# A change to a kernel

A Trainium2 kernel in raw Bass. Each change is traced through the code before it is run; then its result is given, and at the end why.

## The inputs

From the reference program:

~~~python
D_MODEL = 1024
BATCH = 1
SEQ = 1024
DEPTH = 2
DEC_BATCH = 8
DEC_SEQ = 4
PAST_LEN = 4096
PAGE_SIZE = 128
N_MIXERS = 2
N_ATTN_LAYERS = (DEPTH + 1) // 2
N_SSM_LAYERS = DEPTH // 2
N_HEADS = 8
Q_LORA = 384
KV_LORA = 256
QK_NOPE = 64
QK_ROPE = 32
QK_HEAD = QK_NOPE + QK_ROPE
V_HEAD = 64
ROPE_THETA = 10000.0
Q_BLOCK = 128
D_SSM = D_MODEL
SSM_GROUP = 16
N_GROUPS = D_SSM // SSM_GROUP
SSM_STATE = 64
DT_MIN = 0.001
DT_MAX = 0.1
D_FF = 2816
CONV_W = 3
NORM_EPS = 1e-6
kernel_name = 'mla_s5_convffn_hybrid_step'
~~~

The reference program's inputs, by name, type and shape:

~~~text
x_prompt: float32 [1, 1024, 1024]
x_sample: float32 [8, 4, 1024]
cache_ckv: float32 [1, 320, 128, 256]
cache_kpe: float32 [1, 320, 128, 32]
state_ssm_re: float32 [1, 8, 64, 64]
state_ssm_im: float32 [1, 8, 64, 64]
state_conv: float32 [2, 8, 2, 5632]
page_table: int32 [8, 32]
attn_norm: float32 [1, 1024]
attn_w_in: float32 [1, 1024, 672]
attn_q_lat_norm: float32 [1, 384]
attn_w_q_up: float32 [1, 384, 768]
attn_kv_lat_norm: float32 [1, 256]
attn_w_kv_up: float32 [1, 256, 1024]
attn_q_norm: float32 [1, 96]
attn_k_norm: float32 [1, 96]
attn_w_out: float32 [1, 512, 1024]
ssm_norm: float32 [1, 1024]
ssm_w_in: float32 [1, 1024, 1024]
ssm_log_dt: float32 [1, 64, 64]
ssm_a_re: float32 [1, 64, 64]
ssm_a_im: float32 [1, 64, 64]
ssm_b_re: float32 [1, 64, 64, 16]
ssm_b_im: float32 [1, 64, 64, 16]
ssm_c_re: float32 [1, 64, 16, 64]
ssm_c_im: float32 [1, 64, 16, 64]
ssm_d: float32 [1, 1024]
ssm_w_out: float32 [1, 1024, 2048]
ffn_norm: float32 [2, 1024]
ffn_w_up: float32 [2, 1024, 5632]
ffn_conv_w: float32 [2, 3, 5632]
ffn_conv_b: float32 [2, 5632]
ffn_w_down: float32 [2, 2816, 1024]
~~~

## The kernel

This version passes the check below. Parts that the changes do not touch are left out, as marked.

~~~python
import itertools
import math
from contextlib import ExitStack
import numpy as np
import concourse.bass as bass
from concourse import mybir
F32 = mybir.dt.float32
F32R = mybir.dt.float32r
I32 = mybir.dt.int32
ACT = mybir.ActivationFunctionType
ALU = mybir.AluOpType
AXX = mybir.AxisListType.X
P = 128
DM, KT = 1024, 8
TP, NSEQ, NDEC = 1024, 8, 4
# ... lines 16 to 20 left out
H, QL, KVL, NOPE, ROPE, VH = 8, 384, 256, 64, 32, 64
QKH = NOPE + ROPE
PROJ = QL + KVL + ROPE
SCALE = float(QKH) ** -0.5
PAST, PAGE = 4096, 128
NPAGE = PAST // PAGE
# ... lines 27 to 42 left out
def project(nc, io, resid, consts, keep):
    ident = consts["ident"]
    qT, kT, v_all, qT_s, kT_s, c_new = (keep[n] for n in ("qT", "kT", "v_all", "qT_s", "kT_s", "c_new"))
    with ExitStack() as ctx:
        def sb(name, shape, dt=F32):
            return ctx.enter_context(nc.sbuf_tensor("pj_" + name, shape, dt))
        def ps(name, shape):
            return ctx.enter_context(nc.psum_tensor("pj_" + name, shape, F32))
        def sem(name):
            return ctx.enter_context(nc.semaphore("pj_" + name))
# ... lines 53 to 57 left out
        g_kv = sb("g_kv", [P, KVL])
# ... lines 59 to 70 left out
        spare = keep["o_all"][:, :, :].rearrange("p b n -> p (b n)")[:, -(QL + KVL + 2 * H * ROPE):]
        lat = spare[:, 0:QL + KVL]
        rtmp = spare[:, QL + KVL:].rearrange("p (a h r) -> p a h r", a=2, h=H)
        turn = ps("turn", [P, 8, P])
        pj = ps("pj", [P, 2, 512])
        pq = ps("pq", [P, 2, 512])
        pkv = ps("pkv", [P, 2, 512])
# ... lines 78 to 121 left out
        def _(sp):
# ... lines 123 to 139 left out
            sp.dma_start(g_kv[:, :], io["attn_kv_lat_norm"].to_broadcast([P, KVL])).then_inc(wts_in, 16)
# ... lines 141 to 179 left out
        def _(pe):
            def turn_x(b):
# ... lines 182 to 185 left out
                for k in range(KT):
                    mm = nc.tensor.transpose(turn[:, k, 0:n], xb[0:n, k * P:(k + 1) * P], ident[0:n, 0:n])
# ... lines 188 to 200 left out
            def turn_latents(b, later):
# ... lines 202 to 205 left out
                for k in range(5):
                    mm = nc.tensor.transpose(turn[:, k, 0:n], lat[0:n, k * P:(k + 1) * P], ident[0:n, 0:n])
# ... lines 208 to 229 left out
            def turn_heads(b, first, done):
                n = rows_of(b)
                for h in range(H):
                    mm = nc.tensor.transpose(turn[0:QKH, h, 0:n], qk[0:n, first + h, :], ident[0:n, 0:n])
                mm.then_inc(done, 1)
            def turn_key_weights():
                heads = w_kv[:, :, :].rearrange("p k (h d) -> p k h d", h=H)
                pe.wait_ge(pj_kept, NB)
                for k, bank in enumerate((pj, pq)):
                    if k == 1:
                        pe.wait_ge(qk_kept, NB)
                    for h in range(H):
                        mm = nc.tensor.transpose(bank[0:NOPE, h // 4, (h % 4) * P:(h % 4 + 1) * P], heads[:, k, h, 0:NOPE], ident[:, :])
# ... lines 243 to 271 left out
        def _(act):
# ... lines 273 to 299 left out
            def latent_squares(b):
# ... lines 301 to 305 left out
                nc.scalar.activation(junk[0:n, QL:QL + KVL], proj[0:n, QL:QL + KVL], ACT.Square, scale=float(KVL) ** -0.5,
# ... lines 307 to 365 left out
        def _(dve):
# ... lines 367 to 382 left out
            def norm_latents(b):
# ... lines 384 to 392 left out
                nc.vector.scalar_tensor_tensor(out=lat[0:n, QL:], in0=proj[0:n, QL:QL + KVL], scalar=stat[0:n, 11:12],
                                               in1=g_kv[0:n, :], op0=ALU.mult, op1=ALU.mult)
                raw = proj[0:n, QL + KVL:]
# ... lines 396 to 403 left out
                if n == TS:
                    nc.vector.tensor_copy(c_new[:, 0:KVL], lat[0:n, QL:])
# ... lines 406 to 461 left out
def make_constants(nc, ctx):
    ident = ctx.enter_context(nc.sbuf_tensor("ident", [P, P], F32))
    ones = ctx.enter_context(nc.sbuf_tensor("ones", [P, P], F32))
    cleared = ctx.enter_context(nc.semaphore("consts_cleared"))
    with nc.Block() as block:
        @block.gpsimd
        def _(pool):
            nc.gpsimd.memset(ident[:, :], 0.0).then_inc(cleared, 1)
            nc.gpsimd.memset(ones[:, :], 1.0)
            pool.wait_ge(cleared, 1)
            nc.gpsimd.affine_select(out=ident[:, :], in_=ident[:, :], compare_op=ALU.not_equal, fill=1.0,
                                    base=0, pattern=[[-1, P]], channel_multiplier=1)
    return {"ident": ident, "ones": ones}
# ... lines 475 to 487 left out
LD, AR, AI, DT, MAG, TH, N1, R, HALF, SN, SH, LR1, DEN, CR, CI, X1, X2, CO = range(18)
MUL, ADD, SUB = ALU.mult, ALU.add, ALU.subtract
# ... lines 490 to 520 left out
class Preparation:
    def __init__(self, nc, sb, sem, consts, early, bank):
        self.nc, self.consts, self.early, self.bank = nc, consts, early, bank
# ... lines 524 to 547 left out
    def on_tensor(self, pe):
        nc, ident = self.nc, self.consts["ident"]
        for n in range(3):
            mm = nc.tensor.transpose(self.bank[:, 0, n * NPR:(n + 1) * NPR], self.early.natural[:, n, :], ident[0:NPR, 0:NPR])
        mm.then_inc(self.turned, 1)
        for n in range(2):
            for y in range(2):
                mm = nc.tensor.transpose(self.bank[:, 0, 512 + (2 * n + y) * P:512 + (2 * n + y + 1) * P], self.early.s_nat[:, n, y, :], ident[:, :])
        mm.then_inc(self.turned, 1)
        for n in range(2):
            for y in range(PK):
                mm = nc.tensor.transpose(self.bank[:, 1, (n * PK + y) * P:(n * PK + y + 1) * P], self.early.c_nat[:, n, y, :], ident[:, :])
# ... lines 560 to 574 left out
    def functions(self, act):
# ... lines 576 to 579 left out
        nc.scalar.activation(v[:, SH, :], v[:, HALF, :], ACT.Sin).then_inc(self.funcs_done, 1)
# ... lines 581 to 597 left out
    def arguments(self, pool):
# ... lines 599 to 611 left out
        self.nc.gpsimd.tensor_scalar(c(HALF), c(R), 0.5, None, MUL).then_inc(self.args_done, 1)
# ... lines 613 to 696 left out
def attend_prompt(nc, io, consts, keep, o_all, prep_dram):
    ident, qT, kT, v_all = consts["ident"], keep["qT"], keep["kT"], keep["v_all"]
    NQ = TP // P
    NPROBS = 4
    with ExitStack() as ctx:
        def sb(name, shape, dt=F32):
            return ctx.enter_context(nc.sbuf_tensor("pa_" + name, shape, dt))
        def sem(name):
            return ctx.enter_context(nc.semaphore("pa_" + name))
# ... lines 706 to 730 left out
        KK = KVL // P
        groups = [[(j, min(4, i + 1 - j)) for j in range(0, i + 1, 4)] for i in range(NQ)]
        before = [sum(len(g) for g in groups[:i]) for i in range(NQ)]
# ... lines 734 to 764 left out
        def _(pe):
# ... lines 766 to 776 left out
            def turns(h, i):
                n = h * NQ + i
                pe.wait_ge(p_done, n + 1)
                for x, (j, m) in enumerate(groups[i]):
# ... lines 781 to 783 left out
                    for y in range(m):
                        mm = nc.tensor.transpose(turn[:, (before[i] + x) % 2, y, :], probs[:, i % NPROBS, (j + y) * P:(j + y + 1) * P],
                                                 ident[:, :])
                    mm.then_inc(p_turned, 1)
            def values(h, i):
                n = h * NQ + i
                if isinstance(n, int) and n == 1:
                    pe.wait_ge(qc_kept, KK)
# ... lines 792 to 805 left out
            def head(h, half, first):
                for i in range(NQ):
                    score(h, half, i)
                    if first and i < KK:
# ... lines 810 to 826 left out
        def _(dve):
# ... lines 828 to 855 left out
            def keep_cached_queries():
                dve.wait_ge(qc_done, KK)
                for k in range(KK):
                    nc.vector.tensor_copy(qc[:, k, :, :].rearrange("p b (h t) -> p b h t", h=H),
                                          out[:, 1, k * H * TS:(k + 1) * H * TS].rearrange("p (h b t) -> p b h t", h=H, b=NSEQ)).then_inc(qc_kept, 1)
            def head(h, first):
                for i in range(NQ):
                    row_top(h, i)
                    if first and i == KK - 1:
# ... lines 865 to 894 left out
                for x, (j, m) in enumerate(groups[i]):
                    if (before[i] + x) % 2 == 1:
                        act.wait_ge(p_turned, h * GT + before[i] + x + 1)
                        if x == 0 and (not isinstance(n, int) or n >= 2):
                            act.wait_ge(o_done, n - 1)
                        act.wait_ge(pt_kept, h * GT + before[i] + x)
                        nc.scalar.activation(probsT[:, i % 2, j:j + m, :], turn[:, 1, 0:m, :], ACT.Copy).then_inc(pt_kept, 1)
            def head(h, first):
                for i in range(NQ):
                    exponentials(h, i)
                    if i > 1 or not first:
                        keep_probsT(*back(h, i, 2))
            prep.keep(act)
            head(0, True)
            prep.functions(act)
            head(1, False)
            with act.Fori(1, H // 2) as hp:
                head(hp * 2, False)
                head(hp * 2 + 1, False)
            keep_probsT(H - 1, NQ - 2)
            keep_probsT(H - 1, NQ - 1)
def attend_cache(nc, io, consts, keep, o_new, w_out):
    ident, ones = consts["ident"], consts["ones"]
    qT_s, kT_s, c_new = keep["qT_s"], keep["kT_s"], keep["c_new"]
    QC = H * NDEC
    KK = KVL // P
    GP = 4
    EP = (NPAGE + 1) // 3
    NG = NPAGE // GP
    RG = 4
    NS = P // QC
    HALF = H * NOPE // 2
    with ExitStack() as ctx:
        def sb(name, shape, dt=F32):
            return ctx.enter_context(nc.sbuf_tensor("ca_" + name, shape, dt))
        def ps(name, shape):
            return ctx.enter_context(nc.psum_tensor("ca_" + name, shape, F32))
        def sem(name):
            return ctx.enter_context(nc.semaphore("ca_" + name))
        table = keep["table"]
        w_kv = keep["w_kv"][:, :, :].rearrange("p k (h d) -> p k h d", h=H)
        wa_hi = sb("wa_hi", [P, KK, HALF], F32R)
        wa_lo = sb("wa_lo", [P, KK, HALF], F32R)
        wb_hi = sb("wb_hi", [P, 2, KK, HALF + QC], F32R)
        wb_lo = sb("wb_lo", [P, 2, KK, HALF + QC], F32R)
        shared = sb("shared", [P, H * KVL])
        probs = shared[:, 0:(NPAGE + 1) * QC].rearrange("p (n c) -> p n c", c=QC)
        qc = keep["qc"]
        qc_hi = sb("qc_hi", [P, KK, NSEQ, QC], F32R)
        q_rope = sb("q_rope", [P, NSEQ, QC])
        q_rep = sb("q_rep", [P, NSEQ, QC])
        q_diag = keep["raw"][:, :].rearrange("p (b y c) -> p b y c", b=NSEQ, y=GP)
        mask = sb("mask", [TS, NSEQ, NDEC])
        s_new = sb("s_new", [TS, NSEQ, H, NDEC])
        cache = sb("cache", [P, 2, NPAGE, KVL + 1])
# ... lines 950 to 957 stand in the diff
        rms = sb("rms", [P, 3, 2, GP, H])
        eps = sb("eps", [P, 1])
        tops = sb("tops", [P, NG + 1, QC])
        scores = sb("scores", [P, 2, NPAGE + 1, QC])
        top = sb("top", [P, QC])
        top_row = sb("top_row", [QC, 1])
        top_diag = sb("top_diag", [QC, QC])
        inv_mass = sb("inv_mass", [P, 1])
        part = sb("part", [P, KVL + 1])
        mean_cT = keep["inv"][:, 0:KK * H * TS].rearrange("p (k h b t) -> p k h b t", k=KK, h=H, b=NSEQ)
        gather = sb("gather", [P, NS, QC])
        tc = ps("tc", [P, 2, 512])
        kn = ps("kn", [P, 2, 2, 512])
        rope_bank = ps("rope_bank", [P, 512])
        tk, sr = rope_bank[:, 0:P], rope_bank[:, P:2 * P]
        misc = ps("misc", [P, 512])
        w_out_in = sem("w_out_in")
        ones_set = sem("ones_set")
        mask_made = sem("mask_made")
        rope_put = sem("rope_put")
        rope_rep = sem("rope_rep")
        wk_split = sem("wk_split")
        qc_kept = sem("qc_kept")
        ready = sem("ready")
        new_done = sem("new_done")
        page_in = [sem(f"page_in{g}") for g in range(RG)]
        c_turned = sem("c_turned")
        ch_done = sem("ch_done")
        cl_done = sem("cl_done")
        kn_done = sem("kn_done")
        sq_done = sem("sq_done")
        ss_done = sem("ss_done")
        pages_free = sem("pages_free")
        page_done = sem("page_done")
        kpe_turned = sem("kpe_turned")
        kpeT_kept = sem("kpeT_kept")
        kpe_sqd = sem("kpe_sqd")
        kpe_ss = sem("kpe_ss")
        sr_done = sem("sr_done")
        sr_kept = sem("sr_kept")
        s_kept = sem("s_kept")
        q_put = sem("q_put")
# ... lines 1000 to 1010 left out
        mass_summed = sem("mass_summed")
        mean_done = sem("mean_done")
        mean_turned = sem("mean_turned")
        mean_kept = sem("mean_kept")
        o_done = sem("o_done")
        o_kept = sem("o_kept")
        kh = w_kv[:, :, :, 0:NOPE]
        def sequences(eng, step):
            step(0)
            step(1)
            with eng.Fori(1, NSEQ // 2 - 1) as half:
                step(half * 2)
                step(half * 2 + 1)
            for b in range(NSEQ - 2, NSEQ + 2):
                step(b)
        def stream(b, page, at):
            for p in range(NPAGE):
                if not isinstance(b, int) or b < NSEQ:
                    page(b, p)
                if p in at:
                    at[p](b)
        def behind(work, b, p):
            if p >= 2:
                work(b, p - 2)
            elif not isinstance(b, int) or b > 0:
                work(b - 1, NPAGE - 2 + p)
        def arrivals(b, p):
            return 32 * GP * (b * (NG // RG) + p // (GP * RG) + 1)
# ... lines 1039 to 1044 stand in the diff
            def page(b, p):
                g = b * NG + p // GP
                if p % GP == 0 and (not isinstance(g, int) or g >= RG):
                    sp.wait_ge(page_done, (g - RG + 1) * GP)
                    sp.wait_ge(kpe_sqd, g - RG + 1)
                    if p == 0:
                        sp.wait_ge(pages_free, (g - RG + 1) * GP)
                phys = sp.value_load(table[0:1, bass.ds(b * NPAGE + p, 1)], min_val=0, max_val=io["cache_ckv"].shape[1] - 1)
                at = p // GP % RG
                sp.dma_start(cache[:, b % 2, p, 0:KVL], io["cache_ckv"][0, phys]).then_inc(page_in[at], 16)
                sp.dma_start(kpe[:, at, p % GP, :], io["cache_kpe"][0, phys]).then_inc(page_in[at], 16)
            sequences(sp, lambda b: stream(b, page, {}))
            sp.dma_start(w_out[:, :, :], io["attn_w_out"][0].rearrange("(k p) n -> p k n", p=P)).then_inc(w_out_in, 16)
            sp.wait_ge(w_out_in, 16)
        @block.gpsimd
        def _(pool):
            nc.gpsimd.memset(q_diag[:, :, :, :], 0.0)
            nc.gpsimd.memset(cache[:, :, :, KVL:], 1.0)
            nc.gpsimd.memset(scores[:, :, NPAGE, :], NEG)
            nc.gpsimd.memset(tops[:, NG, :], NEG)
            nc.gpsimd.memset(eps[:, :], EPS)
            nc.gpsimd.memset(mask[:, :, :], 0.0)
            nc.gpsimd.memset(c_new[:, KVL:], 1.0).then_inc(ones_set, 1)
            pool.wait_ge(ones_set, 1)
            nc.gpsimd.affine_select(out=mask[:, :, :], in_=mask[:, :, :], compare_op=ALU.is_ge, fill=NEG,
                                    base=0, pattern=[[-NDEC, NSEQ], [0, NDEC]], channel_multiplier=1).then_inc(mask_made, 1)
            pool.wait_ge(mask_made, 1)
            nc.gpsimd.affine_select(out=mask[:, :, :], in_=mask[:, :, :], compare_op=ALU.is_ge, fill=NEG,
                                    base=0, pattern=[[NDEC, NSEQ], [1, NDEC]], channel_multiplier=-1).then_inc(mask_made, 1)
            def page(b, p):
                if p % GP == 0:
                    g = b * NG + p // GP
                    at = p // GP % RG
                    pool.wait_ge(page_in[at], arrivals(b, p))
                    if not isinstance(g, int) or g >= RG:
                        pool.wait_ge(kpe_ss, g - RG + 1)
                    nc.gpsimd.tensor_tensor(kpe_sq[:, at, :, :], kpe[:, at, :, :], kpe[:, at, :, :], ALU.mult).then_inc(kpe_sqd, 1)
            sequences(pool, lambda b: stream(b, page, {}))
        @block.tensor
        def _(pe):
# ... lines 1085 to 1099 stand in the diff
                at = p // GP % RG
                pe.wait_ge(page_in[at], arrivals(b, p))
                if not isinstance(g, int) or g >= 1:
                    pe.wait_ge(sr_kept, g)
                nc.tensor.transpose(tk, kpe[:, at, :, :].rearrange("p y d -> p (y d)"), ident[:, :]).then_inc(kpe_turned, 1)
            def rope_scores(b, p):
                g = b * NG + p // GP
                pe.wait_ge(kpeT_kept, g + 1)
                nc.tensor.matmul(sr, kpeT[:, p // GP % 2, :], q_diag[:, b, :, :].rearrange("p y c -> p (y c)"),
# ... lines 1109 to 1118 stand in the diff
                if p == 0:
                    if isinstance(b, int) and b == 0:
                        pe.wait_ge(wk_split, 4)
                    pe.wait_ge(q_put, 2 * (b + 1))
                s = b % 2
# ... lines 1124 to 1132 stand in the diff
                if after and p % GP == 1:
                    turn_kpe(*after)
                if after and p % GP == 3:
                    rope_scores(*after)
            def turn_top(b):
                if in_range(b, 1, NSEQ):
                    pe.wait_ge(top_done, b)
                    if not isinstance(b, int) or b >= 2:
                        pe.wait_ge(mean_kept, b - 1)
                    nc.tensor.transpose(misc[0:QC, 0:P], top[:, :], ident[:, :]).then_inc(top_turned, 1)
            def spread_top(b):
                if in_range(b, 1, NSEQ):
                    pe.wait_ge(diag_done, b)
                    nc.tensor.matmul(misc[:, 0:QC], ones[0:QC, :], top_diag[:, :], start=True, stop=True).then_inc(top_spread, 1)
            def values(b):
                if in_range(b, 1, NSEQ):
                    pe.wait_ge(p_done, 3 * b)
                    for pg in range(NPAGE):
                        strip = slice(pg % NS * QC, (pg % NS + 1) * QC)
                        mm = nc.tensor.matmul(misc[strip, 0:KVL + 1], probs[:, pg, :], cache[:, (b - 1) % 2, pg, :],
                                              start=(pg < NS), stop=(NPAGE - NS < pg), tile_position=(0, strip.start))
                    mm.then_inc(pages_free, NPAGE)
                    mm = nc.tensor.matmul(misc[0:QC, 0:KVL + 1], probs[0:TS, NPAGE, :], c_new[:, :], start=False, stop=True)
                    mm.then_inc(pv_done, 1)
            def sum_mass(b):
                if in_range(b, 2, NSEQ):
                    pe.wait_ge(gather_made, 1)
                    pe.wait_ge(part_kept, b - 1)
                    nc.tensor.matmul(misc[:, KVL + 8:KVL + 9], gather[:, :, :].rearrange("p s c -> p (s c)"), part[:, KVL:],
                                     start=True, stop=True).then_inc(mass_summed, 1)
            def turn_mean(b):
                if in_range(b, 2, NSEQ):
                    pe.wait_ge(mean_done, b - 1)
                    for k in range(KK):
# ... lines 1167 to 1173 stand in the diff
            rope_scores(0, 0)
            def step(b):
                stream(b, page, {3: sum_mass, 5: turn_mean, 8: turn_top, 11: spread_top, 20: values})
            sequences(pe, step)
            pe.wait_ge(mean_kept, NSEQ)
            for h in range(H):
                for k in range(KK):
                    mm = nc.tensor.matmul(kn[0:TS, 0, 0, h * VH:(h + 1) * VH], mean_cT[:, k, h, :, :].rearrange("p b t -> p (b t)"),
                                          w_kv[:, k, h, NOPE:], start=(k == 0), stop=(k == KK - 1))
            mm.then_inc(o_done, 1)
        @block.scalar
        def _(act):
            act.wait_ge(rope_put, 1)
            for y in range(GP):
                act.dma_start(q_rep[y * ROPE:(y + 1) * ROPE, :, :], q_rope[NOPE:QKH, :, :]).then_inc(rope_rep, 16)
            nc.scalar.activation(qc_hi[:, :, :, :], qc, ACT.Copy).then_inc(qc_kept, 1)
            nc.scalar.activation(wa_hi[:, :, :].rearrange("p k (h d) -> p k h d", h=H // 2), kh[:, :, 0:H // 2, :], ACT.Copy).then_inc(wk_split, 1)
            for s in range(2):
                for k in range(KK):
# ... lines 1193 to 1203 stand in the diff
                if not isinstance(n, int) or n >= 2:
# ... lines 1205 to 1211 stand in the diff
                    if p == 0 and (not isinstance(b, int) or b >= 2):
                        act.wait_ge(p_done, 3 * (b - 1))
                    nc.scalar.activation(scores[:, b % 2, p:p + GP, :], sr.rearrange("p (y c) -> p y c", y=GP), ACT.Copy).then_inc(sr_kept, 1)
                if p % GP == 2 and next_group(b, p):
                    keep_kpeT(*next_group(b, p))
                if p % GP == 2 and p > GP:
                    root(b, p // GP - 1)
            def keep_kpeT(b, p):
                g = b * NG + p // GP
                act.wait_ge(kpe_turned, g + 1)
                if not isinstance(g, int) or g >= 2:
                    act.wait_ge(sr_done, g - 1)
                nc.scalar.activation(kpeT[:, p // GP % 2, :], tk, ACT.Copy).then_inc(kpeT_kept, 1)
            act.wait_ge(ones_set, 1)
            keep_kpeT(0, 0)
            def root(b, g):
                act.wait_ge(ms_done, b * NG + g + 1)
                nc.scalar.activation(rms[:, 1, g % 2, :, :], rms[:, 0, g % 2, :, :], ACT.Sqrt, scale=1.0 / QKH, bias=eps[:, 0:1]).then_inc(sd_done, 1)
            def last_root(b):
                if in_range(b, 1, NSEQ):
                    root(b - 1, NG - 1)
            def exponentials(b, part):
                if in_range(b, 1, NSEQ):
                    if part == 0:
                        act.wait_ge(shifted, 2 * b)
                        if not isinstance(b, int) or b >= 2:
                            act.wait_ge(pv_done, b - 1)
                    own = slice(part * EP, (part + 1) * EP)
                    nc.scalar.activation(probs[:, own, :], scores[:, (b - 1) % 2, own, :], ACT.Exp, scale=SCALE).then_inc(p_done, 1)
            def keep_meanT(b):
                if in_range(b, 2, NSEQ):
                    act.wait_ge(mean_turned, b - 1)
                    nc.scalar.activation(mean_cT[:, :, :, b - 2, :], misc[:, 0:KK * QC].rearrange("p (k h t) -> p k h t", k=KK, h=H),
# ... lines 1245 to 1253 left out
        def _(dve):
# ... lines 1255 to 1257 left out
            nc.vector.tensor_tensor(gather[:, 0, :], ident[:, 0:QC], ident[:, QC:2 * QC], ALU.add)
            for g in range(2, NS):
                dve.drain()
                nc.vector.tensor_tensor(gather[:, 0, :], gather[:, 0, :], ident[:, g * QC:(g + 1) * QC], ALU.add)
            dve.drain()
            for g in range(1, NS):
                copied = nc.vector.tensor_copy(gather[:, g, :], gather[:, 0, :])
            copied.then_inc(gather_made, 1)
            dve.wait_ge(new_done, 1)
            dve.wait_ge(mask_made, 2)
            nc.vector.tensor_tensor(s_new[:, :, :, :].rearrange("p b h t -> p h b t"),
                                    rope_bank[0:TS, 0:H * TS].rearrange("p (h b t) -> p h b t", h=H, b=NSEQ),
                                    mask[:, :, :].unsqueeze(1).to_broadcast([TS, H, NSEQ, NDEC]), ALU.add).then_inc(ready, 1)
            dve.wait_ge(ones_set, 1)
            dve.wait_ge(rope_rep, 16 * GP)
            for y in range(GP):
                nc.vector.tensor_copy(q_diag[y * ROPE:(y + 1) * ROPE, :, y, :], q_rep[y * ROPE:(y + 1) * ROPE, :, :]).then_inc(ready, 1)
            dve.wait_ge(wk_split, 2)
            nc.vector.tensor_tensor(wa_lo[:, :, :].rearrange("p k (h d) -> p k h d", h=H // 2), kh[:, :, 0:H // 2, :],
                                    wa_hi[:, :, :].rearrange("p k (h d) -> p k h d", h=H // 2), ALU.subtract).then_inc(wk_split, 1)
            for s in range(2):
                for k in range(KK):
                    split = nc.vector.tensor_tensor(wb_lo[:, s, k, 0:HALF].rearrange("p (h d) -> p h d", h=H // 2), kh[:, k, H // 2:, :],
                                                    wb_hi[:, s, k, 0:HALF].rearrange("p (h d) -> p h d", h=H // 2), ALU.subtract)
            split.then_inc(wk_split, 1)
            dve.wait_ge(qc_kept, 1)
            def put_queries(b):
                if not isinstance(b, int) or b >= 2:
                    dve.wait_ge(page_done, (b - 1) * NPAGE)
# ... lines 1287 to 1297 stand in the diff
                dve.wait_ge(sq_done, n + 1)
                dve.wait_ge(sr_kept, g + 1)
                cur = scores[:, b % 2, p, :]
                nc.vector.tensor_tensor(cur, cur, kn[:, p % 2, 1, HALF:HALF + QC], ALU.add).then_inc(s_kept, 1)
                nc.vector.tensor_reduce(ssum[:, b % 2, p, :], sq[:, p % 2, :].rearrange("p (h d) -> p h d", h=H),
                                        AXX, ALU.add).then_inc(ss_done, 1)
                if p % GP == 0:
                    dve.wait_ge(kpe_sqd, g + 1)
                    nc.vector.tensor_reduce(ssum_pe[:, b % 2, p:p + GP], kpe_sq[:, p // GP % RG, :, :], AXX, ALU.add).then_inc(kpe_ss, 1)
# ... lines 1307 to 1313 stand in the diff
                if p % GP == 3 and p > GP:
                    scale_group(b, p // GP - 1)
            def group_square(b, g):
                own = slice(g * GP, (g + 1) * GP)
                dve.drain()
                nc.vector.tensor_tensor(rms[:, 0, g % 2, :, :], ssum[:, b % 2, own, :],
                                        ssum_pe[:, b % 2, own].unsqueeze(2).to_broadcast([P, GP, H]), ALU.add).then_inc(ms_done, 1)
            def scale_group(b, g):
                dve.wait_ge(sd_done, b * NG + g + 1)
                nc.vector.reciprocal(rms[:, 2, g % 2, :, :], rms[:, 1, g % 2, :, :])
                dve.drain()
                cur = scores[:, b % 2, g * GP:(g + 1) * GP, :]
                flat = cur.rearrange("p g (h t) -> p (g h) t", h=H)
                nc.vector.tensor_tensor(flat, flat, rms[:, 2, g % 2, :, :].rearrange("p g h -> p (g h)").unsqueeze(2).to_broadcast([P, GP * H, NDEC]), ALU.mult)
                dve.drain()
                nc.vector.tensor_reduce(tops[:, g, :], cur.rearrange("p g c -> p c g"), AXX, ALU.max)
            def begin(b):
                keep_part(b)
                if in_range(b, 1, NSEQ):
                    group_square(b - 1, NG - 1)
                    new = s_new[:, b - 1, :, :].rearrange("p h t -> p (h t)")
                    nc.vector.tensor_copy(scores[0:TS, (b - 1) % 2, NPAGE, :], new)
                    nc.vector.tensor_copy(tops[0:TS, NG, :], new)
            def last_group(b):
                if in_range(b, 1, NSEQ):
                    scale_group(b - 1, NG - 1)
            def column_top(b):
                if in_range(b, 1, NSEQ):
                    dve.drain()
                    nc.vector.tensor_reduce(top[:, :], tops[:, :, :].rearrange("p g c -> p c g"), AXX, ALU.max).then_inc(top_done, 1)
            def row_top(b):
                if in_range(b, 1, NSEQ):
                    dve.wait_ge(top_turned, b)
                    nc.vector.tensor_reduce(top_row[:, :], misc[0:QC, 0:P], AXX, ALU.max)
                    dve.drain()
                    nc.vector.tensor_scalar(top_diag[:, :], ident[0:QC, 0:QC], top_row[:, 0:1], None, ALU.mult).then_inc(diag_done, 1)
            def shift(b, part):
                if in_range(b, 1, NSEQ):
                    dve.wait_ge(top_spread, b)
                    own = slice(0, NPAGE // 2) if part == 0 else slice(NPAGE // 2, NPAGE + 1)
                    cur = scores[:, (b - 1) % 2, own, :]
                    nc.vector.tensor_tensor(cur, cur, misc[:, 0:QC].unsqueeze(1).to_broadcast([P, own.stop - own.start, QC]), ALU.subtract).then_inc(shifted, 1)
            def mean(b):
                if in_range(b, 2, NSEQ):
                    dve.wait_ge(mass_summed, b - 1)
                    nc.vector.reciprocal(inv_mass[:, :], misc[:, KVL + 8:KVL + 9])
                    dve.drain()
                    nc.vector.tensor_scalar(part[:, 0:KVL], part[:, 0:KVL], inv_mass[:, 0:1], None, ALU.mult).then_inc(mean_done, 1)
            def keep_part(b):
                if in_range(b, 2, NSEQ):
                    dve.wait_ge(pv_done, b - 1)
                    nc.vector.tensor_copy(part[:, :], misc[:, 0:KVL + 1]).then_inc(part_kept, 1)
# ... lines 1366 to 1373 left out
            nc.vector.tensor_copy(o_new[:, :], kn[0:TS, 0, 0, :]).then_inc(o_kept, 1)
# ... lines 1375 to 1388 left out
        mm = nc.tensor.matmul(out[0:n, b:b + 1], squares[:, b * P:b * P + n], ones[:, 0:1], start=True, stop=True)
# ... lines 1390 to 1394 left out
        mm = nc.tensor.matmul(out[c], ones[0:n, :], diagonals[0:n, TOKENS[c]], start=True, stop=True)
    return mm
BLOCKS = ((slice(0, P), slice(0, NB - 1)), (slice(0, TS), slice(NB - 1, NB)))
def add_attention(nc, io, consts, resid, o_all, o_new, inv, raw, w):
    ident = consts["ident"]
    KO = H * VH // P
    with ExitStack() as ctx:
        def sb(name, shape, dt=F32):
            return ctx.enter_context(nc.sbuf_tensor("ao_" + name, shape, dt))
        def sem(name):
            return ctx.enter_context(nc.semaphore("ao_" + name))
# ... lines 1406 to 1432 left out
        def _(pe):
            for b in range(NB):
# ... lines 1435 to 1438 left out
                for k in range(KO):
                    mm = nc.tensor.transpose(turn[b % NTURN][:, k, 0:n], src[:, k * P:(k + 1) * P], ident[0:n, 0:n])
# ... lines 1441 to 1466 left out
        def _(dve):
            for b in range(NB):
                n = rows(b)
                dve.wait_ge(hi_done, b + 1)
                nc.vector.tensor_tensor(oT_lo[:, :, b * P:b * P + n], turn[b % NTURN][:, :, 0:n], oT_hi[:, :, b * P:b * P + n], ALU.subtract).then_inc(lo_done, 1)
            for k in range(KO):
                dve.wait_ge(w_split, k + 1)
                nc.vector.tensor_tensor(w_lo[:, k, :], w[:, k, :], w_hi[:, k, :], ALU.subtract).then_inc(w_low, 1)
# ... lines 1475 to 1489 left out
def ffn(nc, io, consts, resid, shared, layer, sum_after):
    ident = consts["ident"]
# ... lines 1492 to 1495 left out
    with ExitStack() as ctx:
        def sb(name, shape, dt=F32):
            return ctx.enter_context(nc.sbuf_tensor(pre + name, shape, dt))
        def sem(name):
            return ctx.enter_context(nc.semaphore(pre + name))
# ... lines 1501 to 1620 left out
        def _(pool):
            def low_down(g, jj):
                pool.wait_ge(wd_hi_done, g * GJ + jj + 1)
                hi, lo = down_weights(g)
                if lo is not wd_lo:
                    pool.wait_ge(up_done, 2 * (NT - 1) + jj + 1)
                nc.gpsimd.tensor_tensor(lo[:, jj, :], wd[:, :], hi[:, jj, :], ALU.subtract).then_inc(wd_lo_done, 1)
# ... lines 1628 to 1635 left out
        def _(pe):
            def turn_small():
                pe.wait_ge(small_in, 16 * (len(small) + 2))
                for n in range(len(small) + 1):
                    mm = nc.tensor.transpose(down[:, n // 5, n % 5 * 2 * NU:(n % 5 + 1) * 2 * NU], natural[:, n, :],
                                             ident[0:2 * NU, 0:2 * NU])
                    if n % 5 == 4:
                        mm.then_inc(small_turned, 1)
            def turn_last():
                pe.wait_ge(conv_done, 2 * NT)
                for n in range(NSEQ + 1):
                    mm = nc.tensor.transpose(up[0:2 * NU, 0, n // 4, n % 4 * P:(n % 4 + 1) * P],
                                             last[:, n, :, :].rearrange("p r t -> p (r t)"), ident[:, :])
# ... lines 1649 to 1669 left out
            def down_pair(g):
                pe.wait_ge(a_lo_done, GJ * (g + 1))
                pe.wait_ge(wd_lo_done, GJ * (g + 1))
                hi, lo = down_weights(g)
                for m in range(KT):
                    for c in range(NCH):
# ... lines 1676 to 1679 left out
                        for jj in range(GJ):
                            own_hi, own_lo = activations(g * GJ + jj)
                            for q, (w, a) in enumerate(((hi, own_hi), (hi, own_lo), (lo, own_hi))):
# ... lines 1683 to 1706 left out
        def _(act):
# ... lines 1708 to 1716 left out
            def high_down(g, jj):
                act.wait_ge(wd_in, 16 * (g * GJ + jj + 1))
                hi = down_weights(g)[0]
                if hi is not wd_hi:
# ... lines 1721 to 1723 left out
                nc.scalar.activation(hi[:, jj, :], wd[:, :], ACT.Copy).then_inc(wd_hi_done, 1)
# ... lines 1725 to 1799 left out
        def _(dve):
            def low_up(j, half):
# ... lines 1802 to 1804 left out
                nc.vector.tensor_tensor(wu_lo[:, half, :, :], raw, wu_hi[:, half, :, :], ALU.subtract).then_inc(wu_lo_done, 1)
            low_up(0, 0)
            for k in range(KT):
                dve.wait_ge(h_hi_done, k + 1)
                nc.vector.scalar_tensor_tensor(out=h_lo[:, k, :], in0=resid[:, k, :], scalar=gain[:, k:k + 1], in1=h_hi[:, k, :],
                                               op0=ALU.mult, op1=ALU.subtract).then_inc(h_lo_done, 1)
# ... lines 1811 to 1817 left out
                if k == 6:
# ... lines 1819 to 1823 left out
                    nc.vector.tensor_tensor(diagonals[:, 0:TP].rearrange("p (b q) -> p b q", q=P), consts["ident"][:, :].unsqueeze(1).to_broadcast(shape),
                                            column[:, 1, 0:NB - 1].unsqueeze(2).to_broadcast(shape), ALU.mult).then_inc(diag_set, 1)
                    nc.vector.tensor_scalar(diagonals[0:TS, TP:], consts["ident"][0:TS, 0:TS], column[0:TS, 1, NB - 1:], None, ALU.mult).then_inc(diag_set, 1)
# ... lines 1827 to 1882 left out
            def low(j, side):
# ... lines 1884 to 1886 left out
                hi, lo = activations(j)
                op = nc.vector.tensor_tensor(lo[:, own], conv[:, 0, own], hi[:, own], ALU.subtract)
# ... lines 1889 to 1951 left out
def write_out(nc, io, consts, resid):
    ident = consts["ident"]
    with ExitStack() as ctx:
        def sem(name):
            return ctx.enter_context(nc.semaphore("wo_" + name))
# ... lines 1957 to 1965 left out
        def _(pe):
            for b in range(NB):
# ... lines 1968 to 1970 left out
                for k in range(KT):
                    mm = nc.tensor.transpose(turn[0:n, b % 4, k * P:(k + 1) * P], resid[:, k, b * P:b * P + n], ident[:, :])
# ... lines 1973 to 1999 left out
def s5_layer(nc, io, consts, resid, shared, prep_dram):
    ident = consts["ident"]
# ... lines 2002 to 2007 left out
    with ExitStack() as ctx:
        def sb(name, shape, dt=F32):
            return ctx.enter_context(nc.sbuf_tensor("sm_" + name, shape, dt))
        def ps(name, shape):
            return ctx.enter_context(nc.psum_tensor("sm_" + name, shape, F32))
        def sem(name):
            return ctx.enter_context(nc.semaphore("sm_" + name))
# ... lines 2015 to 2049 left out
        both = carve([2, PK, L, GC])
# ... lines 2051 to 2057 left out
        acc = ps("acc", [P, NCH, 512])
        vin = ps("vin", [P, 2, 512])
        wide = ps("wide", [P, 2, 512])
        corner = ps("corner", [P, 512])
# ... lines 2062 to 2112 left out
        cl_done = sem("cl_done")
# ... lines 2114 to 2244 left out
        def _(pool):
# ... lines 2246 to 2275 left out
            nc.gpsimd.tensor_tensor(d_wide[:, :, :], d_wide[:, :, :], ident[0:GC, 0:GC].unsqueeze(1).to_broadcast([GC, NG, GC]), MUL).then_inc(d_ready, 1)
# ... lines 2277 to 2290 left out
            def outputs(m):
# ... lines 2292 to 2301 left out
                pool.sem_inc(cl_done, 1)
# ... lines 2303 to 2309 left out
        def _(pe):
# ... lines 2311 to 2328 left out
            def turn_gains(m):
                pe.wait_ge(g_done, 2 * (m + 1))
                pe.wait_ge(evac_done, m + 1)
                for n in range(2):
                    for x in range(PK):
                        mm = nc.tensor.transpose(acc[:, n, x * P:(x + 1) * P], g[m % 2][:, n, x, :, :], ident[:, :])
# ... lines 2335 to 2371 left out
            def group_outputs(m):
                pe.wait_ge(toep_kept, 2 * (m + 1))
                pe.wait_ge(cl_done, m + 1)
# ... lines 2375 to 2415 left out
            def turn_states():
                pe.wait_ge(end_put, KT)
                for n in range(2):
                    for half in range(2):
                        mm = nc.tensor.transpose(wide[:, 1, (2 * n + half) * P:(2 * n + half + 1) * P],
                                                 end[:, n, half * 4:(half + 1) * 4, :].rearrange("p b x -> p (b x)"), ident[:, :])
                for n in range(2):
                    mm = nc.tensor.transpose(corner[0:NPR, n * P:(n + 1) * P], end[:, n, NSEQ, :], ident[:, :])
# ... lines 2424 to 2585 left out
        def _(dve):
            def low(m):
                dve.wait_ge(w_hi_done, m + 1)
                nc.vector.tensor_tensor(w_lo[:, m % 2, :, :], w, w_hi[:, m % 2, :, :], ALU.subtract).then_inc(w_lo_done, 1)
# ... lines 2590 to 2597 left out
            def set_diagonals():
# ... lines 2599 to 2603 left out
                nc.vector.tensor_tensor(ut[:, 0:TP].rearrange("p (b q) -> p b q", q=P), ident[:, :].unsqueeze(1).to_broadcast(shape),
                                        column[:, 1, 0:NB - 1].unsqueeze(2).to_broadcast(shape), ALU.mult).then_inc(diag_set, 1)
                nc.vector.tensor_scalar(ut[0:TS, TP:], ident[0:TS, 0:TS], column[0:TS, 1, NB - 1:], None, ALU.mult).then_inc(diag_set, 1)
# ... lines 2607 to 2673 left out
            def y_low(k):
                dve.wait_ge(y_hi_done, k + 1)
                nc.vector.tensor_tensor(h_lo[:, k, :], y_raw[k % SLOTS], h_hi[:, k, :], ALU.subtract).then_inc(y_lo_done, 1)
            low(0)
            for k in range(KT):
                dve.wait_ge(h_hi_done, k + 1)
                nc.vector.scalar_tensor_tensor(out=h_lo[:, k, :], in0=resid[:, k, :], scalar=gain[:, k:k + 1], in1=h_hi[:, k, :],
                                               op0=ALU.mult, op1=ALU.subtract).then_inc(h_lo_done, 1)
# ... lines 2682 to 2731 left out
def build(nc, io):
# ... lines 2733 to 2738 left out
    with ExitStack() as ctx:
        def sb(name, shape, stack=ctx, dt=F32):
            return stack.enter_context(nc.sbuf_tensor(name, shape, dt))
# ... lines 2742 to 2747 left out
        with ExitStack() as mixer:
            keep = {"gains": gains, "inv": inv, "raw": raw, "qT_s": sb("qT_s", [QKH, H, TS], mixer), "kT_s": sb("kT_s", [QKH, H, TS], mixer),
                    "c_new": sb("c_new", [TS, KVL + 1], mixer)}
            o_all = keep["o_all"] = sb("o_all", [P, TP // P, H * VH], mixer)
            o_new = sb("o_new", [TS, H * VH], mixer)
            keep["w_kv"] = sb("w_kv", [P, KVL // P, H * (NOPE + VH)], mixer)
            keep["table"] = o_new[0:1, 0:NSEQ * NPAGE].bitcast(I32)
            keep["wkT"] = (raw, inv)
            keep["qc"] = inv[:, KVL // P * H * TS:2 * (KVL // P) * H * TS].rearrange("p (k b c) -> p k b c", k=KVL // P, b=NSEQ)
# ... lines 2757 to 2783 left out
def kernel(**inputs):
# ... lines 2785 to 2788 left out
    outputs = {
        "y_prompt": (1, TP, DM), "y_sample": (NSEQ, NDEC, DM),
        "new_ckv_prompt": (1, 1, TP, KVL), "new_kpe_prompt": (1, 1, TP, ROPE),
        "new_ssm_re_prompt": (1, 1, NG, NST), "new_ssm_im_prompt": (1, 1, NG, NST),
        "new_conv_prompt": (2, 1, 2, 2 * DFF),
        "new_ckv_sample": (1, NSEQ, NDEC, KVL), "new_kpe_sample": (1, NSEQ, NDEC, ROPE),
# ... lines 2795 to 2815 left out
~~~

## The check

Each version is built for the chip and then run in the instruction-level simulator with its race detector on. The run must end, and the outputs must be finite and agree with the reference within bounds. A version can fail by a data race, a semaphore race, a deadlock, NaN or inf, wrong values, a read of memory that it has not written, or a refusal by the build. The simulator fills memory that was never written with NaN and refuses most reads of bytes that still belong to an earlier tile. The race detector takes semaphore waits and drains, with what follows from them, as order. Queue order serves between TensorE's matmuls and transposes, except in the row-tile case below; on another engine it does not order a compute instruction's write after an earlier compute instruction's read, whatever the distance. It also counts as data races, when nothing orders them, two engines on one PSUM bank and 32-partition quadrant, reads included; two matmuls from different row tiles of one tiling mode into one bank and quadrant; and two Pool instructions in which different Q7 cores both read or both write the same 16 partitions, the cores being counted from each operand's start partition. A wait on an engine's compute instruction covers its earlier compute instructions. Most reads of SBUF or PSUM bytes last written under another tensor's name are refused, padding included.

## Change 1, to the kernel above

~~~diff
--- before.py
+++ after.py
@@ -950,8 +950,8 @@
         kpe = sb("kpe", [P, RG, GP, ROPE])
         kpe_sq = sb("kpe_sq", [P, RG, GP, ROPE])
         kpeT = sb("kpeT", [P, 2, P])
-        cT_hi = sb("cT_hi", [P, 2, KVL], F32R)
-        cT_lo = sb("cT_lo", [P, 2, KVL], F32R)
+        cT_hi = sb("cT_hi", [P, 2, 2, KVL], F32R)
+        cT_lo = sb("cT_lo", [P, 2, 2, KVL], F32R)
         sq = sb("sq", [P, 2, H * NOPE])
         ssum = sb("ssum", [P, 2, NPAGE, H])
         ssum_pe = sb("ssum_pe", [P, 2, NPAGE])
@@ -1039,6 +1039,8 @@
         def next_group(b, p):
             q = p - p % GP + GP
             return (b, q) if q < NPAGE else None if isinstance(b, int) and b == NSEQ - 1 else (b + 1, 0)
+        def pair_of(b, p):
+            return b * (NPAGE // 2) + p // 2
         block = ctx.enter_context(nc.Block())
         @block.sync
         def _(sp):
@@ -1085,15 +1087,16 @@
             for h in range(H):
                 mm = nc.tensor.matmul(rope_bank[0:TS, h * TS:(h + 1) * TS], kT_s[:, h, :], qT_s[:, h, :], start=True, stop=True)
             mm.then_inc(new_done, 1)
-            def turn_page(b, p):
-                n = b * NPAGE + p
+            def turn_pages(b, p):
+                n = pair_of(b, p)
                 if p % GP == 0:
                     pe.wait_ge(page_in[p // GP % RG], arrivals(b, p))
                 if not isinstance(n, int) or n >= 2:
                     pe.wait_ge(cl_done, n - 1)
-                for k in range(KK):
-                    mm = nc.tensor.transpose(tc[:, p % 2, k * P:(k + 1) * P],
-                                             cache[:, b % 2, p, k * P:(k + 1) * P], ident[:, :])
+                for y in range(2):
+                    for k in range(KK):
+                        mm = nc.tensor.transpose(tc[:, p // 2 % 2, y * KVL + k * P:y * KVL + (k + 1) * P],
+                                                 cache[:, b % 2, p + y, k * P:(k + 1) * P], ident[:, :])
                 mm.then_inc(c_turned, 1)
             def turn_kpe(b, p):
                 g = b * NG + p // GP
@@ -1109,10 +1112,11 @@
                                  start=True, stop=True).then_inc(sr_done, 1)
             def page(b, p):
                 n = b * NPAGE + p
-                ahead = (b, p + 1) if p + 1 < NPAGE else None if isinstance(b, int) and b == NSEQ - 1 else (b + 1, 0)
-                if ahead:
-                    turn_page(*ahead)
-                pe.wait_ge(cl_done, n + 1)
+                if p % 2 == 0:
+                    ahead = (b, p + 2) if p + 2 < NPAGE else None if isinstance(b, int) and b == NSEQ - 1 else (b + 1, 0)
+                    if ahead:
+                        turn_pages(*ahead)
+                    pe.wait_ge(cl_done, pair_of(b, p) + 1)
                 if not isinstance(n, int) or n >= 2:
                     pe.wait_ge(sq_done, n - 1)
                     pe.wait_ge(s_kept, n - 1)
@@ -1124,9 +1128,9 @@
                 split = ((cT_hi, wa_hi, wb_hi), (cT_hi, wa_lo, wb_lo), (cT_lo, wa_hi, wb_hi))
                 for x, (c, wa, wb) in enumerate(split):
                     for k in range(KK):
-                        nc.tensor.matmul(kn[:, p % 2, 0, 0:HALF], c[:, p % 2, k * P:(k + 1) * P], wa[:, k, :],
+                        nc.tensor.matmul(kn[:, p % 2, 0, 0:HALF], c[:, p // 2 % 2, p % 2, k * P:(k + 1) * P], wa[:, k, :],
                                          start=(x == 0 and k == 0), stop=(x == 2 and k == KK - 1))
-                        mm = nc.tensor.matmul(kn[:, p % 2, 1, 0:HALF + QC], c[:, p % 2, k * P:(k + 1) * P], wb[:, s, k, :],
+                        mm = nc.tensor.matmul(kn[:, p % 2, 1, 0:HALF + QC], c[:, p // 2 % 2, p % 2, k * P:(k + 1) * P], wb[:, s, k, :],
                                               start=(x == 0 and k == 0), stop=(x == 2 and k == KK - 1))
                 mm.then_inc(page_done, 1)
                 after = next_group(b, p)
@@ -1167,7 +1171,7 @@
                         mm = nc.tensor.matmul(misc[:, k * QC:(k + 1) * QC], part[:, k * P:(k + 1) * P], gather[:, 0, :], start=True, stop=True)
                     mm.then_inc(mean_turned, 1)
             pe.sem_inc(pages_free, NPAGE - (RG - 1) * GP)
-            turn_page(0, 0)
+            turn_pages(0, 0)
             pe.wait_ge(ready, 1)
             turn_kpe(0, 0)
             pe.wait_ge(ready, 1 + GP)
@@ -1193,11 +1197,11 @@
                     copied = nc.scalar.activation(wb_hi[:, s, k, 0:HALF].rearrange("p (h d) -> p h d", h=H // 2), kh[:, k, H // 2:, :], ACT.Copy)
             copied.then_inc(wk_split, 1)
             def hi(b, p):
-                n = b * NPAGE + p
+                n = pair_of(b, p)
                 act.wait_ge(c_turned, n + 1)
                 if not isinstance(n, int) or n >= 2:
-                    act.wait_ge(page_done, n - 1)
-                nc.scalar.activation(cT_hi[:, p % 2, :], tc[:, p % 2, 0:KVL], ACT.Copy).then_inc(ch_done, 1)
+                    act.wait_ge(page_done, 2 * (n - 1))
+                nc.scalar.activation(cT_hi[:, p // 2 % 2, :, :].rearrange("p y k -> p (y k)"), tc[:, p // 2 % 2, :], ACT.Copy).then_inc(ch_done, 1)
             def squares(b, p):
                 n = b * NPAGE + p
                 act.wait_ge(page_done, n + 1)
@@ -1205,7 +1209,8 @@
                     act.wait_ge(ss_done, n - 1)
                 nc.scalar.activation(sq[:, p % 2, :].rearrange("p (a c) -> p a c", a=2), kn[:, p % 2, :, 0:HALF], ACT.Square).then_inc(sq_done, 1)
             def page(b, p):
-                hi(b, p)
+                if p % 2 == 0:
+                    hi(b, p)
                 behind(squares, b, p)
                 if p % GP == 0:
                     act.wait_ge(sr_done, b * NG + p // GP + 1)
@@ -1287,11 +1292,12 @@
                 nc.vector.tensor_copy(wb_hi[:, b % 2, :, HALF:], qc[:, :, b, :]).then_inc(q_put, 1)
                 nc.vector.tensor_tensor(wb_lo[:, b % 2, :, HALF:], qc[:, :, b, :], qc_hi[:, :, b, :], ALU.subtract).then_inc(q_put, 1)
             def lo(b, p):
-                n = b * NPAGE + p
+                n = pair_of(b, p)
                 dve.wait_ge(ch_done, n + 1)
                 if not isinstance(n, int) or n >= 2:
-                    dve.wait_ge(page_done, n - 1)
-                nc.vector.tensor_tensor(cT_lo[:, p % 2, :], tc[:, p % 2, 0:KVL], cT_hi[:, p % 2, :], ALU.subtract).then_inc(cl_done, 1)
+                    dve.wait_ge(page_done, 2 * (n - 1))
+                nc.vector.tensor_tensor(cT_lo[:, p // 2 % 2, :, :].rearrange("p y k -> p (y k)"), tc[:, p // 2 % 2, :],
+                                        cT_hi[:, p // 2 % 2, :, :].rearrange("p y k -> p (y k)"), ALU.subtract).then_inc(cl_done, 1)
             def sums(b, p):
                 n = b * NPAGE + p
                 g = b * NG + p // GP
@@ -1307,7 +1313,8 @@
             def page(b, p):
                 if p == 0:
                     put_queries(b)
-                lo(b, p)
+                if p % 2 == 0:
+                    lo(b, p)
                 behind(sums, b, p)
                 if p % GP == 1 and p > GP:
                     group_square(b, p // GP - 1)
~~~

### Trace

1. The diff, hunk by hunk.
 - `cT_hi` and `cT_lo` go from `[P, 2, KVL]` to `[P, 2, 2, KVL]` F32R, in SBUF.
 - `pair_of(b, p)` is added: `b * 16 + p // 2`.
 - `turn_page` becomes `turn_pages`: four transposes fill PSUM bank `tc[:, p // 2 % 2]`, with one `c_turned` per pair.
 - PE `page` turns ahead and waits on `cl_done` at even `p` only.
 - The matmuls take `c[:, p // 2 % 2, p % 2, ...]`.
 - The prelude calls `turn_pages(0, 0)`.
 - ACT `hi` handles a pair: `c_turned`, `page_done`, `ch_done`, 512 columns; ACT `page` calls it at even `p`.
 - DVE `lo` handles a pair (`ch_done`, `page_done`, `cl_done`); DVE `page` calls it at even `p`.

2. Space. Growth is 2 × 256 × 4 = 2048 bytes for each of two tensors, 4096 bytes per partition. Is `attend_cache` near the limit? `cache` alone is 2·32·257·4 = 65792, so the total needs bytes. Its tensors after the change:
 - `wa_hi`, `wa_lo`: 2·2048 = 4096.
 - `wb_hi`, `wb_lo`: 2·(2·2·288·4) = 9216, running 13312.
 - `shared` 8192, `qc_hi` 2048, `q_rope` and `q_rep` 2048: 25600.
 - `mask` 128, `s_new` 1024: 26752.
 - `cache` 65792: 92544.
 - `kpe`, `kpe_sq` 4096, `kpeT` 1024: 97664.
 - `cT_hi`, `cT_lo` 8192: 105856.
 - `sq` 4096, `ssum` 2048, `ssum_pe` 256: 112256.
 - `rms` 768, `eps` 4, `tops` 1152, `scores` 8448: 122628.
 - `top` 128, `top_row` 4, `top_diag` 128, `inv_mass` 4, `part` 1028, `gather` 512: 124432.

3. Tensors from outside that are alive meanwhile.
 - `resid[:, k, b * P:b * P + n]` over eight `k` and 1024 + 32 tokens: 33792. It is an argument of both `project` and `add_attention`.
 - `ident`, `ones`: 1024.
 - `raw`: `q_diag` views all of it as 8·4·c, and `sr` needs y·c = 128, so c = 32 and the size is 4096.
 - `inv`: `keep["qc"]` ends at column 2·2·8·32 = 1024, so at least 4096.
 - `qT_s`, `kT_s` 2048; `c_new` 257·4 = 1028.
 - `o_all` 8·512·4 = 16384; `o_new` 2048; `w_kv` 2·1024·4 = 8192.
 - `w_out`, loaded as "(k p) n -> p k n" from 512 × 1024: 4·1024·4 = 16384.

 Sum: 33792 + 1024 + 4096 + 4096 + 2048 + 1028 + 16384 + 2048 + 8192 + 16384 = 89092. Tensors of 32 partitions count in full, since the Trainium skill's SBUF page gives one size per partition and no tensor here shares another's columns by partition.

4. Total after: 124432 + 89092 = 213524. The Trainium skill ("SBUF — State Buffer") gives 224 KiB active less 16 KiB of descriptor scratch, about 208 KiB = 212992 bytes. The total is 532 bytes over, before `gains` and any padding. Before the change it is 209428, which leaves 3564 bytes, less than the 4096 added.

5. Can an item in that sum be an alias? `w_out` is allocated outside the function (the line is left out). It cannot lie in `o_all` or `resid`, which feed `add_attention`; `w_kv` is smaller and is read to the end; the `ca_` tensors do not exist when it is passed. If it is a view of an older buffer, that buffer stays allocated with at least 16384 bytes. `q_diag` in `raw`, `mean_cT` and `qc` in `inv`, and `table` in `o_new` are already overlaid. The allocation of `resid` is also unseen, but its shape follows from its indices. The finding stands, subject to the exact reserve.

6. Is PSUM changed? `tc` is still `[P, 2, 512]`, two banks. `y * KVL + k * P` gives 0, 128, 256, 384, ending at 512, inside one bank. Total PSUM is unaltered.

7. Bank reuse. Pair n waits `cl_done >= n - 1`, so pairs 0..n-2 are subtracted. For n = 2 that is `cl_done >= 1`: pair 0 left bank 0. DVE waits `ch_done`, so ACT has left it too. Middle, b = 3, p = 10: n = 53, wait 52, which covers pair 51 in the same bank. Last, n = 127: wait 126. ACT and DVE do not read one bank together, because `dve.wait_ge(ch_done, n + 1)` separates them.

8. Reuse of `cT_hi` and `cT_lo`. Pair n overwrites pair n-2, whose last page index is 2n-3, so a count of 2n-2 is needed; `2 * (n - 1)` is that. DVE's read of old `cT_hi` precedes those matmuls through PE's `cl_done` wait. At odd `p` the PE wait is dropped, but the even page's `pair_of(b, p) + 1` already covers both halves.

9. Could earlier lookahead deadlock? PE page (0,0) turns pair 1 (pages 2, 3) in the group already awaited; page 2 turns pair 2 and waits for group 1. Page (0,30) turns pair 16, whose load needs `pages_free` 20, supplied by the initial 32 - 12. Page (1,30) needs 52 = 20 + 32, from `values(1)` at p = 20. Loads of group g need `page_done` 4g - 12, while PE stands at page 4g - 2. ACT `hi` at even p needs `c_turned` from PE page p - 2 and `page_done` p - 2. No cycle appears.

10. Do other buffers lose order with the odd `cl_done` wait? `kn` keeps `sq_done` and `s_kept` at n - 1; `wb_hi` keeps `q_put`; `misc` uses its own `top_turned`, `diag_done`, `p_done`, `part_kept` and `mean_done` waits; `rope_bank` uses `sr_kept` and `kpeT_kept`. Each remains printed and unaltered.

11. Operands. The flattened `(y k)` of `cT_hi[:, s, :, :]` is 512 contiguous columns, matching `tc[:, s, :]`. DVE takes one PSUM input. The stationary slice keeps 128 columns. Every written half is read under the same name.

12. Weighing. Ordering, counts and values close. The one fault is space: 213524 bytes at least, against 212992. Allocation precedes any simulated instruction, so a refusal by the build is expected first. The doubt is the unseen allocation of `w_out` and `resid` and the exact reserve.

Verdict before the run: the build refuses it (chance of passing: 21 in 100).

### Result

The version passed the check. It also gave the right result on a Trainium2 chip.

## Why change 1 passed

A near version failed with a data race:

~~~text
PsumBankConflict: PSUM bank conflict (core 0): PE WRITE(ca_tc) and the earlier Activation READ(ca_tc) both use PSUM bank 0, partitions 0-31, and nothing orders them: the earlier instruction is Activation instruction #251 and engine PE is only synchronized with Activation instructions through #250.
Prior Instruction I-12074 : ACT Activation wait:S[ca_c_turned]>=1 out=[dt.float32r@ca_cT_hi_set:[[1024, 128], [1, 256]]] in=[dt.float32@ca_tc_set:[[1024, 128], [1, 256]], 0, 1, 0] func=ActivationFunctionType.Copy  update:S[ca_ch_done]++1
[cut]
~~~

From that version to this one (the hunks that bear on the fault; 8 others are left out):

~~~diff
--- before.py
+++ after.py
@@ -923,6 +923,4 @@
     NG = NPAGE // GP
     RG = 4
-    AHEAD = 2
-    RT = 2 * AHEAD
     NS = P // QC
     HALF = H * NOPE // 2
@@ -969,6 +967,5 @@
         mean_cT = keep["inv"][:, 0:KK * H * TS].rearrange("p (k h b t) -> p k h b t", k=KK, h=H, b=NSEQ)
         gather = sb("gather", [P, NS, QC])
-        tc_bank = ps("tc", [P, 2, 512])
-        tc = [tc_bank[:, r % 2, r // 2 * KVL:(r // 2 + 1) * KVL] for r in range(RT)]
+        tc = ps("tc", [P, 2, 512])
         kn = ps("kn", [P, 2, 2, 512])
         rope_bank = ps("rope_bank", [P, 512])
@@ -1089,13 +1088,14 @@
                 mm = nc.tensor.matmul(rope_bank[0:TS, h * TS:(h + 1) * TS], kT_s[:, h, :], qT_s[:, h, :], start=True, stop=True)
             mm.then_inc(new_done, 1)
-            def turn_page(b, p):
-                n = b * NPAGE + p
+            def turn_pages(b, p):
+                n = pair_of(b, p)
                 if p % GP == 0:
                     pe.wait_ge(page_in[p // GP % RG], arrivals(b, p))
-                if not isinstance(n, int) or n >= RT:
-                    pe.wait_ge(cl_done, n - RT + 1)
-                for k in range(KK):
-                    mm = nc.tensor.transpose(tc[p % RT][:, k * P:(k + 1) * P],
-                                             cache[:, b % 2, p, k * P:(k + 1) * P], ident[:, :])
+                if not isinstance(n, int) or n >= 2:
+                    pe.wait_ge(cl_done, n - 1)
+                for y in range(2):
+                    for k in range(KK):
+                        mm = nc.tensor.transpose(tc[:, p // 2 % 2, y * KVL + k * P:y * KVL + (k + 1) * P],
+                                                 cache[:, b % 2, p + y, k * P:(k + 1) * P], ident[:, :])
                 mm.then_inc(c_turned, 1)
             def turn_kpe(b, p):
@@ -1113,8 +1113,9 @@
             def page(b, p):
                 n = b * NPAGE + p
-                ahead = (b, p + AHEAD) if p + AHEAD < NPAGE else None if isinstance(b, int) and b == NSEQ - 1 else (b + 1, p + AHEAD - NPAGE)
-                if ahead:
-                    turn_page(*ahead)
-                pe.wait_ge(cl_done, n + 1)
+                if p % 2 == 0:
+                    ahead = (b, p + 2) if p + 2 < NPAGE else None if isinstance(b, int) and b == NSEQ - 1 else (b + 1, 0)
+                    if ahead:
+                        turn_pages(*ahead)
+                    pe.wait_ge(cl_done, pair_of(b, p) + 1)
                 if not isinstance(n, int) or n >= 2:
                     pe.wait_ge(sq_done, n - 1)
~~~

The riskiest place is the reuse of a `tc` bank: PE turns ahead while ACT and DVE read. `tc[:, p // 2 % 2, ...]` keeps a pair in one bank and puts the next pair in the other. Pair 2 returns to bank 0 only after `pe.wait_ge(cl_done, n - 1)`, a count of 1. DVE's `lo` first waits `ch_done`, so that count covers both the ACT and the DVE read of pair 0. The same holds up to pair 127, which waits for 126.

The near version placed pages by `tc_bank[:, r % 2, ...]`, so pages 0 and 2 shared bank 0 in different columns. With `AHEAD = 2`, `page(0, 0)` turned page 2 before its own `cl_done` wait, and `n >= RT` put no wait on any page below 4. The message's ACT instruction waits `c_turned` at 1 and reads 256 columns of `ca_tc`, so it is page 0's `hi`; the PE write is page 2's transpose, the only later write to bank 0 with no `cl_done` wait before it. Disjoint columns did not help: the stated check counts two engines on one bank and quadrant, and the Trainium skill's PSUM page says the same of the chip. Later pages were no safer: `n - RT + 1` covers pages through `n - 4`, and the `cl_done` wait of the last page multiplied covers pages through `n - 3`, but `n - 2` is the one in the same bank.

The trace in hindsight. Steps 4 and 5 went wrong, and step 12 ranked them first. Step 4 declared "532 bytes over" from a sum in which step 3 had charged `w_out` 16384 and `resid` 33792 as separate live buffers, against a limit the skill gives only as "≈208 KiB". The listed products recount correctly, so either a buffer was overcounted or the real limit is larger; the pass does not say which.

Step 5 argued that `w_out` cannot lie in another counted buffer by excluding a few candidates. The print shows the opposite habit: `raw`, `inv`, `o_new` and the end of `o_all` all serve as storage for something else. A margin of 532 bytes resting on inferred allocations and an approximate limit should have stayed a doubt, not a chance of 21. The near version, whose `cT_hi` the message shows with the same 1024 elements per partition, also reached the simulator.

Steps 6 to 11 hold. Step 7 named the wait that matters, without asking what a page-wise bank layout would have done.

To carry over. When transposes run further ahead into a fixed number of PSUM banks, check that the wait before each write covers the last readers of the whole bank, not only of the columns reused. A space excess of a few hundred bytes built on inferred allocations does not decide a forecast.
